# A change to a kernel

A Trainium2 kernel in raw Bass. Each change is traced through the code before it is run; then its result is given, and at the end why.

## The inputs

From the reference program:

~~~python
D_MODEL = 1024
BATCH = 1
SEQ = 256
DEPTH = 1
DEC_BATCH = 8
DEC_SEQ = 8
PAST_LEN = 2048
PAGE_SIZE = 128
M_HEADS = 4
M_V = (2 * D_MODEL) // M_HEADS
M_QK = M_V // 2
M_QK_W = M_HEADS * M_QK
M_V_W = M_HEADS * M_V
S_INNER = 2 * D_MODEL
S_HEADDIM = 64
S_HEADS = S_INNER // S_HEADDIM
S_GROUPS = 4
S_HPG = S_HEADS // S_GROUPS
S_STATE = 128
S_CONV_CH = S_INNER + 2 * S_GROUPS * S_STATE
CONV_W = 4
D_FF = 2816
CHUNK = 128
EPS = 1e-6
N_MOD = 9
SPLITS = (M_QK_W, M_QK_W, M_V_W, M_V_W, M_HEADS, M_HEADS, S_INNER, S_CONV_CH, S_HEADS, D_MODEL, D_MODEL)
IN_W = 2 * M_QK_W + 2 * M_V_W + 2 * M_HEADS + S_INNER + S_CONV_CH + S_HEADS + 2 * D_MODEL
kernel_name = 'hybrid_mlstm_ssd_macaron_adaln_step'
~~~

The reference program's inputs, by name, type and shape:

~~~text
x_prompt: float32 [1, 256, 1024]
x_sample: float32 [8, 8, 1024]
c_prompt: float32 [1, 1024]
c_sample: float32 [8, 1024]
state_mlstm_C: float32 [1, 8, 4, 256, 512]
state_mlstm_n: float32 [1, 8, 4, 256]
state_mlstm_m: float32 [1, 8, 4]
state_mlstm_conv: float32 [1, 8, 3, 2048]
state_ssm: float32 [1, 8, 32, 64, 128]
state_ssm_conv: float32 [1, 8, 3, 3072]
ada_w: float32 [1, 1024, 9216]
ada_b: float32 [1, 9216]
norm_ff1: float32 [1, 1024]
ff1_w1: float32 [1, 1024, 2816]
ff1_w3: float32 [1, 1024, 2816]
ff1_w2: float32 [1, 2816, 1024]
norm_mix: float32 [1, 1024]
w_in: float32 [1, 1024, 13352]
m_conv_w: float32 [1, 4, 2048]
m_conv_b: float32 [1, 2048]
m_if_b: float32 [1, 8]
m_head_g: float32 [1, 2048]
w_pa: float32 [1, 2048, 1024]
s_conv_w: float32 [1, 4, 3072]
s_conv_b: float32 [1, 3072]
s_dt_bias: float32 [1, 32]
s_A_log: float32 [1, 32]
s_D: float32 [1, 32]
s_norm_g: float32 [1, 2048]
w_pb: float32 [1, 2048, 1024]
w_out: float32 [1, 1024, 1024]
norm_ff2: float32 [1, 1024]
ff2_w1: float32 [1, 1024, 2816]
ff2_w3: float32 [1, 1024, 2816]
ff2_w2: float32 [1, 2816, 1024]
final_norm: float32 [1024]
~~~

## The kernel

This version passes the check below. Parts that the changes do not touch are left out, as marked.

~~~python
import concourse.bass as bass
from concourse import mybir
from contextlib import ExitStack
FP32 = mybir.dt.float32
F32R = mybir.dt.float32r
ACT = mybir.ActivationFunctionType
ALU = mybir.AluOpType
AX = mybir.AxisListType
D = 1024
TP, SB, ST = 256, 8, 8
TS = SB * ST
T = TP + TS
KD = D // 128
DFF = 2816
KF = DFF // 128
NSEQ = 1 + SB
NMOD = 9
MH, DV, DK = 4, 512, 256
SH, SG, SN = 32, 4, 128
XCH = 2048
# ... lines 21 to 23 left out
HIST = 3
PADW = HIST + TP + SB * (HIST + ST)
# ... lines 26 to 32 stand in the diff
        self.name, self.parts, self.kc, self.per_panel, self.gu, self.split = name, parts, kc, per_panel, gu, split
# ... lines 34 to 40 stand in the diff
        return (self.g0 + q // self.per_panel) % SLOTS
    def arrivals(self, i, q):
        return i * (16 * self.gp // SLOTS) + 16 * ((self.g0 + q // self.per_panel) // SLOTS + 1)
    def unit(self, i, q):
        return i * self.gu + (self.u0 + q)
    def split_no(self, i, q):
        return i * self.gu + (self.s0 + q)
    def bank(self, q):
        return (self.t0 + q // self.parts) % 4
    def bank_use(self, i, q):
        return i * (self.gt // 4) + (self.t0 + q // self.parts) // 4
    def own(self, i, q):
        return i * self.gt + q // self.parts
def walk(eng, seg, late, now=None, chain=None, per=0, lag=0):
    base = chain.n if chain else 0
    def step(i, q):
        if now:
            now(i, q)
        if isinstance(i, int) and i * seg.gu + q < lag:
            return
        if chain:
            chain.n = base + (i * (seg.gu * per) + (q - lag) * per)
        late(i + (q - lag) // seg.gu, (q - lag) % seg.gu)
# ... lines 64 to 81 left out
class Chain:
    def __init__(self, eng, sem):
        self.eng, self.sem, self.n = eng, sem, 0
    def link(self, ins):
        self.inc(ins)
        self.settle()
# ... lines 88 to 91 left out
        self.eng.wait_ge(self.sem, self.n)
def build(nc, io, out):
# ... lines 94 to 104 stand in the diff
            n = (p + 1) * seg.per_panel
            panel_free.append((seg.split, (split_unit if seg.split else unit) + n))
        if seg.split:
# ... lines 108 to 111 left out
    with ctx:
        def sb(name, shape, dtype=FP32):
            return ctx.enter_context(nc.sbuf_tensor(name, shape, dtype))
# ... lines 115 to 132 left out
        par = sb("par", [128, 336])
# ... lines 134 to 141 left out
        eps_col = sb("eps_col", [128, 1])
        sp2 = sb("sp2", [128, 3, SH])
# ... lines 144 to 151 stand in the diff
        hist = sb("hist", [128, 40, SB * HIST])
        tails = sb("tails", [128, 40, HIST * (1 + SB)])
# ... lines 154 to 162 left out
        mean_var = sb("mean_var", [128, 3, 2])
        coef = sb("coef", [128, 3, 2])
# ... lines 165 to 171 stand in the diff
            for s in shape:
                n *= s
            used[0] = max(used[0], off + n)
            assert off + n <= ARENA, off + n
            v = arena[:, off:off + n]
            if len(shape) == 2:
                v = v.rearrange("p (a b) -> p a b", b=shape[1])
# ... lines 179 to 207 stand in the diff
        t1 = part(3072, DV)
# ... lines 209 to 236 stand in the diff
        slot_in = [sem(f"slot_in{s}") for s in range(SLOTS)]
        unit_done = sem("unit_done")
# ... lines 239 to 245 stand in the diff
            norm_coef hn_ready hn_turned hn_read tail_tr tail_cp xt_mm xt_read bt_mm bt_read cb_mm cb_read
            lastx_mm lastx_read decx_ready hd_mm hd_rhs hd_mm2 hd_read cb_bc t_ready w_exp w_ready y_mm y_read xw_ready
            ph_mm ph_copied hmask_ready ht_mm ht_read up_mm up_done yi_mm yi_read yi_tr yi_add gsq_ready gss_done
            grs_ready gnorm_done fin_ready fin_tr fin_cp pad_zero merged act_chain dve_chain pool_chain""".split()
        S = {n: sem(n) for n in names}
        state_in = [sem(f"state_in{h}") for h in range(MH)]
        ssm_in = [sem(f"ssm_in{r}") for r in range(2)]
        state_out = [sem(f"state_out{h}") for h in range(MH)]
        small_out = sem("small_out")
        tail_sent = [sem(f"tail_sent{h}") for h in range(2)]
# ... lines 256 to 260 left out
        def panel_source(name, p):
# ... lines 262 to 267 left out
            off = IN_OFF["q" if name == "qk" else name]
# ... lines 269 to 271 left out
        def cbuf(h):
            return cb[:, h, :].rearrange("p (d v) -> p d v", v=DV)
        def h_of(ap, b):
# ... lines 275 to 280 stand in the diff
            rows = [
                (pk[0:72, 0, :], io["ada_b"][0].rearrange("(r p) -> r p", p=128)),
# ... lines 283 to 311 left out
            def load(seg, i, q):
# ... lines 313 to 316 left out
                if not isinstance(i, int):
                    if seg.split:
                        sp_.wait_ge(S["lo_done"], i * seg.gu + (seg.s0 + (k - SLOTS + 1) * seg.per_panel))
                    else:
                        sp_.wait_ge(unit_done, i * seg.gu + (seg.u0 + (k - SLOTS + 1) * seg.per_panel))
                elif seg.g0 + seg.gp * i + k >= SLOTS:
                    split, n = panel_free[seg.g0 + seg.gp * i + k - SLOTS]
                    sp_.wait_ge(S["lo_done"] if split else unit_done, n)
                if seg.name in ("up1", "up2"):
                    which = ("ff1_" if seg.name == "up1" else "ff2_") + ("w1" if k % 2 == 0 else "w3")
                    src = io[which][0].rearrange("(k p) n -> p k n", p=128)[:, :, bass.ds(i * 512 + (k // 2) * 256, 256)]
                elif seg.name in ("down1", "down2"):
                    w2 = io["ff1_w2" if seg.name == "down1" else "ff2_w2"][0].rearrange("(e k p) n -> e p k n", p=128, e=2)
# ... lines 330 to 339 stand in the diff
                    for h in range(MH):
                        sp_.wait_ge(state_out[h], b * 16)
                        sp_.dma_start(cbuf(h), c_of(io["state_mlstm_C"], b, h)).then_inc(state_in[h], 16)
            def load_segment(seg):
                def step(i, q):
                    if seg.name == "mo" and isinstance(i, int) and i == 1 and q == 0:
                        memory_loads()
                    load(seg, i, q)
# ... lines 348 to 351 left out
        def _(pool):
# ... lines 353 to 384 left out
            def conv_side(seg, first, padded):
                def step(i, q):
                    r = q % 4
                    c = seg.own(i, q) + first
                    r2 = padded[:, r, TP + HIST:].rearrange("p (b w) -> p b w", w=HIST + ST)
                    if not isinstance(i, int) or seg.gu * i + q >= 4:
                        pool.wait_ge(S["conv_done"], c - 3)
                    nc.gpsimd.tensor_copy(r2[:, :, 0:HIST], hist[:, bass.ds(c, 1), :].rearrange("p o (b w) -> p (o b) w", w=HIST))\
                        .then_inc(S["hist_put"], 1)
                    pool.wait_ge(bank_free[seg.bank(q)], seg.bank_use(i, q) + 1)
                    ch.inc(nc.gpsimd.tensor_copy(tails[:, bass.ds(c, 1), 0:HIST], padded[:, r:r + 1, TP:TP + HIST]))
                    nc.gpsimd.tensor_copy(tails[:, bass.ds(c, 1), HIST:].rearrange("p o (b w) -> p (o b) w", w=HIST),
                                          r2[:, :, ST:]).then_inc(S["tails_saved"], 1)
                    pool.wait_ge(S["tails_saved"], c + 1)
# ... lines 399 to 402 left out
            nc.gpsimd.memset(pad[:, :, 0:HIST], 0.0).then_inc(S["pad_zero"], 1)
            pool.wait_ge(S["pad_zero"], 1)
            ch.link(nc.gpsimd.memset(kwm[64:128, :, :], 0.0))
            nc.gpsimd.memset(v_tok[64:128, 2, :], 0.0).then_inc(S["rows_zero"], 1)
            pool.wait_ge(S["rows_zero"], 1)
            conv_side(segs["qk"], 0, pad)
            def send_tails(first, tiles, prompt, sample, count0):
                for r in range(tiles // 4):
# ... lines 411 to 418 stand in the diff
                for h in range(MH):
                    pool.wait_ge(S["c_updated"], b * MH + (h + 1))
                    pool.dma_start(c_of(out["s_C"], b, h), cbuf(h)).then_inc(state_out[h], 16)
            for h in range(MH):
                pool.wait_ge(S["pc_copied"], 2 * (h + 1))
                pool.dma_start(c_of(out["p_C"], 0, h), cbuf(h)).then_inc(state_out[h], 16)
            pool.wait_ge(S["ws_ready"], 1)
            pool.dma_start(out["p_m"][0], sm[0:1, 6, 4:8]).then_inc(small_out, 16)
            pool.dma_start(out["s_m"].rearrange("o b h -> o (b h)"), sm[0:1, 11, 0:32]).then_inc(small_out, 16)
# ... lines 428 to 442 stand in the diff
                pool.dma_start(hbuf(r), h_of(io["state_ssm"], r)).then_inc(ssm_in[r], 16)
            with pool.Fori(0, SB // 2 - 1) as i:
                for r in range(2):
                    pool.wait_ge(S["up_done"], i * 8 + 4 * (r + 1))
                    pool.dma_start(h_of(out["s_ssm"], i * 2 + r), hbuf(r)).then_inc(state_out[r], 16)
                    pool.wait_ge(state_out[r], i * 16 + (16 * (SB + 1) + 16))
                    pool.dma_start(hbuf(r), h_of(io["state_ssm"], i * 2 + (r + 2))).then_inc(ssm_in[r], 16)
            for r in range(2):
                pool.wait_ge(S["up_done"], (SB // 2 - 1) * 8 + 4 * (r + 1))
                pool.dma_start(h_of(out["s_ssm"], SB - 2 + r), hbuf(r)).then_inc(state_out[r], 16)
# ... lines 453 to 458 left out
            pool.wait_ge(small_out, 7 * 16)
            pool.wait_ge(row_sent, 16)
            for r in range(2):
                pool.wait_ge(tail_sent[r], 5 * 32)
            for h in range(MH):
                pool.wait_ge(state_out[h], 16 * (SB + 1) + (16 * (SB // 2) if h < 2 else 0))
        @block.tensor
        def _(pe):
            def turn(dst, src, rows):
# ... lines 468 to 496 stand in the diff
                walk(pe, seg, step)
            def settle_banks(seg):
                for b in range(4):
                    pe.wait_ge(bank_free[b], (seg.t0 + seg.tiles) // 4)
# ... lines 501 to 533 left out
            ada = segs["ada"]
# ... lines 535 to 543 left out
            def ada_step(i, k):
# ... lines 545 to 552 left out
                ins.then_inc(unit_done, 1)
# ... lines 554 to 559 left out
            pe.wait_ge(S["mod_read"], ada.tiles)
# ... lines 561 to 568 stand in the diff
                ins = mm(aux[1][0:40, 0:T], gate_w[:, kc, :], u_t[:, kc, :], kc == 0, kc == KD - 1)
# ... lines 570 to 576 left out
            vs = segs["v"]
            def turn_v(i, q):
                r = q % 4
                x = aux[r % 2]
                pe.wait_ge(bank_free[vs.bank(q)], vs.bank_use(i, q) + 1)
                if not isinstance(i, int) or vs.gu * i + q >= 2:
                    pe.wait_ge(S["v_copied"], vs.own(i, q) - 1)
# ... lines 584 to 590 stand in the diff
                    n = count0 + r
                    x = aux[3 if count0 == 0 else n % 2]
                    if n > 0 and count0 == 0:
                        pe.wait_ge(S["tail_cp"], n)
                    if count0 and r >= 2:
                        pe.wait_ge(S["tail_cp"], n - 1)
# ... lines 597 to 703 left out
            for h in range(MH):
# ... lines 705 to 710 left out
                mm(banks[2][0:64, :], st_s[0:64, h, 384:448], v_tok[0:64, 2, v_h]).then_inc(S["num_mm"], 1)
                if h > 0:
                    turn_head(h - 1)
# ... lines 714 to 721 stand in the diff
            turn_tails(16, 24, 4)
            pe.wait_ge(S["conv_silu"], 40)
            for n in range(12):
# ... lines 725 to 728 left out
                for j in range(4):
                    src = xbc_t[:, 4 * gr + j, c * 128:min(T, (c + 1) * 128)]
                    dst = b[:, j * 128:(j + 1) * 128] if c < 2 else b[0:64, j * 128:(j + 1) * 128]
                    ins = turn(dst, src, 128)
                ins.then_inc(S["xt_mm"], 1)
            for c in range(3):
# ... lines 735 to 737 left out
                for j in range(4):
                    src = xbc_t[:, 16 + j, c * 128:min(T, (c + 1) * 128)]
                    dst = x[:, j * 128:(j + 1) * 128] if c < 2 else x[0:64, j * 128:(j + 1) * 128]
# ... lines 741 to 800 left out
            def ssm_step(i, r, first, last=False):
# ... lines 802 to 819 left out
                for gr in range(SG):
                    pe.wait_ge(S["ht_read"], b * 4 + (gr + 1))
                    o = slice(64 * (gr % 2), 64 * (gr % 2) + 64)
                    ins = mm(banks[gr // 2][o, :], cm[:, r, gr * TS:(gr + 1) * TS], h_t[:, gr * 512:(gr + 1) * 512], first, last)
# ... lines 824 to 830 stand in the diff
                ssm_step(i, 0, False)
# ... lines 832 to 843 left out
            pe.wait_ge(S["yi_add"], SG)
# ... lines 845 to 849 left out
                ins.then_inc(S["gss_done"], 1)
# ... lines 851 to 865 stand in the diff
                rows = 128 if c < 2 else 64
# ... lines 867 to 875 left out
        def _(act):
            ch = Chain(act, S["act_chain"])
            def copy(dst, src, scale=1.0):
                return nc.scalar.activation(dst, src, ACT.Copy, scale=scale)
# ... lines 880 to 902 left out
            ada = segs["ada"]
            def ada_row(i, k):
                p, b = ada.own(i, k), ada.bank(k)
                act.wait_ge(unit_done, ada.unit(i, k) + 1)
                if not isinstance(i, int) or 4 * i + k >= 2:
                    act.wait_ge(S["mod_turned"], p - 1)
                copy(mod_row[k % 2][:, :], banks[b][:, 0:256]).then_inc(bank_free[b], 1)
            walk(act, ada, ada_row)
            root(0)
            def u_high(n):
                act.wait_ge(S["u_ready"], n + 1)
# ... lines 914 to 929 stand in the diff
                        return
# ... lines 931 to 941 stand in the diff
            u_high(1)
# ... lines 943 to 945 left out
            def conv(seg, first, padded, accs, dst):
                def silu(i, q):
                    c = seg.own(i, q)
                    a = accs[:, q % 4, :]
                    act.wait_ge(S["conv_done"], c + (first + 1))
# ... lines 951 to 953 left out
                def step(i, q):
                    b, r, c = seg.bank(q), q % 4, seg.own(i, q)
                    act.wait_ge(unit_done, seg.unit(i, q) + 1)
                    if not isinstance(i, int) or seg.gu * i + q >= 4:
                        act.wait_ge(S["conv_done"], c + (first - 3))
                        act.wait_ge(S["tails_saved"], c + (first - 3))
                    elif q == 0:
                        act.wait_ge(S["pad_zero"], 1 if first == 0 else 2)
                    copy(padded[:, r, HIST:HIST + TP], banks[b][:, 0:TP])
                    copy(padded[:, r, HIST + TP:].rearrange("p (b w) -> p b w", w=HIST + ST)[:, :, HIST:],
                         sequences(banks[b][:, TP:T])).then_inc(bank_free[b], 1)
                    if not isinstance(i, int) or i + q > 0:
                        silu(i + (q - 1) // seg.gu, (q - 1) % seg.gu)
# ... lines 967 to 972 left out
            vs = segs["v"]
            def v_row(i, q):
                b, r = vs.bank(q), q % 4
                act.wait_ge(unit_done, vs.unit(i, q) + 1)
                if not isinstance(i, int) or vs.gu * i + q >= 4:
                    act.wait_ge(S["v_turned"], vs.own(i, q) - 3)
                copy(v_tmp[:, r, :], banks[b][:, 0:T]).then_inc(bank_free[b], 1)
            act.wait_ge(S["conv_silu"], 16)
            walk(act, vs, v_row, high(vs), None, 0, LAG)
            def copy_tails(first_round, rounds):
                for n in range(first_round, first_round + rounds):
                    x = aux[3 if n < 4 else n % 2]
# ... lines 985 to 991 stand in the diff
                for c, (lo, hi, n) in enumerate(((0, 128, 128), (128, 384, 128), (384, 448, 64))):
                    ch.inc(nc.scalar.activation(dm[0:n, h, lo:hi], dm[0:n, h, lo:hi], ACT.Exp, bias=sm[0:n, 5, 12 + 4 * c + h:13 + 4 * c + h]))
# ... lines 994 to 998 left out
            for r in range(2):
                act.wait_ge(tail_sent[r], 64)
# ... lines 1001 to 1032 left out
            def gate(seg, func, count0, tmp, dst=None):
                def step(i, q):
                    b, r = seg.bank(q), q % 4
                    act.wait_ge(unit_done, seg.unit(i, q) + 1)
                    if dst is None:
                        if not isinstance(i, int) or seg.gu * i + q >= 4 or count0:
                            act.wait_ge(S["gate_used"], seg.own(i, q) + (count0 - 3))
                        o = tmp[:, r:r + 1, :]
                    else:
                        o = dst[:, bass.ds(seg.own(i, q), 1), :]
                    nc.scalar.activation(o, banks[b][:, None, 0:T], func).then_inc(bank_free[b], 1)
# ... lines 1044 to 1055 stand in the diff
                n = 128 if c < 2 else 64
                act.wait_ge(S["bt_mm"], c + 1)
                copy(bt[0:n, c, :], aux[c][0:n, :]).then_inc(S["bt_read"], 1)
# ... lines 1059 to 1083 left out
            for gr in range(SG):
                act.wait_ge(S["gate_used"], 32)
                if gr == 0:
                    for r in range(2):
                        act.wait_ge(state_out[r], 16 * (SB + 1) + 16 * (SB // 2))
# ... lines 1089 to 1092 left out
            for gr in range(SG):
                act.wait_ge(S["gss_done"], gr + 1)
# ... lines 1095 to 1105 stand in the diff
            for n in range(6):
                c, half = divmod(n, 2)
                rows = 128 if c < 2 else 64
                act.wait_ge(S["fin_tr"], n + 1)
                copy(y_rows[0:rows, c, half * 512:(half + 1) * 512], aux[1 + n % 2][0:rows, :]).then_inc(S["fin_cp"], 1)
        @block.vector
        def _(dve):
# ... lines 1113 to 1121 left out
            ada = segs["ada"]
# ... lines 1123 to 1137 left out
            def modulated(n, shift, scale, norm_col):
# ... lines 1139 to 1145 left out
                ch.link(V.tensor_tensor(samples(u_t), samples(u_t), per_token(gain), ALU.mult))
                V.tensor_tensor(samples(u_t), samples(u_t), per_token(mod_of(shift)), ALU.add).then_inc(S["u_ready"], 1)
                dve.wait_ge(S["u_hi_ready"], n + 1)
# ... lines 1149 to 1161 stand in the diff
                        return
# ... lines 1163 to 1171 stand in the diff
                def step(i, q):
                    if q % seg.parts != seg.parts - 1:
                        return
                    kc, b = seg.own(i, q), seg.bank(q)
                    r = q // seg.parts % 4
                    ch.n = base + kc
                    dve.wait_ge(unit_done, seg.unit(i, q) + 1)
                    x1 = x_t[:, bass.ds(kc, 1), 0:TP]
                    ch.inc(V.scalar_tensor_tensor(out=x1, in0=banks[b][:, None, 0:TP], scalar=half_g[:, bass.ds(kc, 1), 0:1].rearrange("p a b -> p (a b)"),
                                                  in1=x1, op0=ALU.mult, op1=ALU.add))
                    V.tensor_tensor(sequences(res_tmp[:, r, :]), sequences(banks[b][:, TP:T]),
                                    half_g[:, bass.ds(kc, 1), 1:NSEQ].rearrange("p o b -> p (o b)").unsqueeze(2).to_broadcast([128, SB, ST]),
                                    ALU.mult).then_inc(bank_free[b], 1)
                    dve.wait_ge(bank_free[b], seg.bank_use(i, q) + 1)
# ... lines 1186 to 1192 stand in the diff
            residual(segs["down1"], 2, 0.5, 0)
            modulated(1, 3, 4, 80)
            def conv(seg, first, padded, accs, b_col, w_col, tiles):
                def step(i, q):
                    r, c = q % 4, seg.own(i, q)
                    dve.wait_ge(bank_free[seg.bank(q)], seg.bank_use(i, q) + 1)
                    dve.wait_ge(S["hist_put"], c + (first + 1))
                    if not isinstance(i, int) or seg.gu * i + q >= 4:
                        dve.wait_ge(S["conv_silu"], c + (first - 3))
                    a, p = accs[:, r, 0:CONVW], padded[:, r, :]
                    ch.link(V.tensor_scalar(a, p[:, 0:CONVW], par[:, bass.ds(c + w_col, 1)], par[:, bass.ds(c + b_col, 1)], ALU.mult, ALU.add))
                    for tap in (1, 2):
                        ch.link(V.scalar_tensor_tensor(out=a, in0=p[:, tap:tap + CONVW], scalar=par[:, bass.ds(c + (w_col + tap * tiles), 1)],
                                                       in1=a, op0=ALU.mult, op1=ALU.add))
                    V.scalar_tensor_tensor(out=a, in0=p[:, 3:3 + CONVW], scalar=par[:, bass.ds(c + (w_col + 3 * tiles), 1)],
                                           in1=a, op0=ALU.mult, op1=ALU.add).then_inc(S["conv_done"], 1)
# ... lines 1209 to 1218 left out
            vs = segs["v"]
# ... lines 1220 to 1224 left out
                V.tensor_copy(v_tok[0:64, 2:3, bass.ds(c * 128, 128)], x[0:64, None, 256:384]).then_inc(S["v_copied"], 1)
# ... lines 1226 to 1289 left out
            for c in range(8):
                h, b = c // 2, banks[c % 4]
                dve.wait_ge(S["kt_mm"], c + 1)
                for blk, n in ((0, 128), (1, 128), (2, 64)):
                    ins = V.tensor_scalar(kw[0:n, blk, c * 128:(c + 1) * 128], b[0:n, blk * 128:(blk + 1) * 128],
                                          sm[0:n, 10, 4 * blk + h:4 * blk + h + 1], None, ALU.mult)
# ... lines 1296 to 1301 stand in the diff
                            n_t[:, :, :].unsqueeze(3).to_broadcast([128, 8, SB, ST]), ALU.mult).then_inc(S["qn_prod"], 1)
# ... lines 1303 to 1308 left out
            V.tensor_tensor(n_t[:, :, :], n_t[:, :, :], banks[0][:, 8:72].rearrange("p (c b) -> p c b", b=SB), ALU.add).then_inc(S["n_new"], 1)
# ... lines 1310 to 1333 left out
            base = ch.n
# ... lines 1335 to 1342 left out
            for h in range(MH):
# ... lines 1344 to 1357 left out
                V.tensor_scalar(coef[:, :, 0], coef[:, :, 0], EPS, None, ALU.add).then_inc(S["var_ready"], 1)
                dve.wait_ge(S["std_ready"], h + 1)
                ch.link(V.reciprocal(coef[:, :, 0], coef[:, :, 0]))
# ... lines 1361 to 1380 stand in the diff
                rows = 128 if c < 2 else 64
                dve.wait_ge(S["xt_mm"], n + 1)
                V.tensor_tensor(xd[0:rows, c, gr * 512:(gr + 1) * 512].rearrange("p (e q) -> p e q", q=64),
                                banks[n % 4][0:rows, :].rearrange("p (e q) -> p e q", q=64),
                                sp[0:rows, c, 4 + 8 * gr:12 + 8 * gr].unsqueeze(2).to_broadcast([rows, 8, 64]), ALU.mult).then_inc(S["xt_read"], 1)
# ... lines 1386 to 1462 left out
            base = ch.n
# ... lines 1464 to 1481 left out
            for gr in range(SG):
                dve.wait_ge(S["yi_tr"], gr + 1)
                y4 = xbc_t[:, 4 * gr:4 * gr + 4, TP:T]
# ... lines 1485 to 1513 stand in the diff
            residual(segs["down2"], 8, 0.5, 2 * KD)
# ... lines 1515 to 1526 left out
def kernel(**inputs):
# ... lines 1528 to 1532 left out
    for name, a in inputs.items():
        a = np.ascontiguousarray(a)
        arrays[f"in_{name}"] = a
        io[name] = nc.dram_tensor(f"in_{name}", a.shape, mybir.dt.from_np(a.dtype), kind="ExternalInput").ap()
# ... lines 1537 to 1541 left out
~~~

## The check

Each version is built for the chip and then run in the instruction-level simulator with its race detector on. The run must end, and the outputs must be finite and agree with the reference within bounds. A version can fail by a data race, a semaphore race, a deadlock, NaN or inf, wrong values, a read of memory that it has not written, or a refusal by the build. The simulator fills memory that was never written with NaN and refuses most reads of bytes that still belong to an earlier tile. The race detector takes semaphore waits and drains, with what follows from them, as order. Queue order serves between TensorE's matmuls and transposes, except in the row-tile case below; on another engine it does not order a compute instruction's write after an earlier compute instruction's read, whatever the distance. It also counts as data races, when nothing orders them, two engines on one PSUM bank and 32-partition quadrant, reads included; two matmuls from different row tiles of one tiling mode into one bank and quadrant; and two Pool instructions in which different Q7 cores both read or both write the same 16 partitions, the cores being counted from each operand's start partition. A wait on an engine's compute instruction covers its earlier compute instructions. Most reads of SBUF or PSUM bytes last written under another tensor's name are refused, padding included.

## Change 1, to the kernel above

~~~diff
--- before.py
+++ after.py
@@ -26,7 +26,7 @@
 CONVW = PADW - HIST
 SLOTS = 4
 LAG = 2
-ARENA = 25616
+ARENA = 24096
 IN_OFF = {"q": 0, "k": 1024, "v": 2048, "mo": 4096, "if": 6144, "z": 6152, "xbc": 8200, "dt": 11272, "ga": 11304, "gb": 12328}
 class Segment:
     def __init__(self, name, tiles, parts, kc, per_panel, gu, split, panel, unit, split_unit, tile):
@@ -34,7 +34,7 @@
         self.g0, self.u0, self.s0, self.t0 = panel, unit, split_unit, tile
         self.tiles, self.units = tiles, tiles * parts
         self.panels, self.gp, self.gt = self.units // per_panel, gu // per_panel, gu // parts
-        self.width = 256 if name == "ada" else 128 * per_panel
+        self.width, self.chunks = (256, kc) if parts == 1 else (128, kc * per_panel)
     def at(self, n):
         return divmod(n, self.gu)
     def slot(self, q):
@@ -94,11 +94,11 @@
     segs, panel, unit, split_unit, tile = {}, 0, 0, 0, 0
     panel_free, split_units = [], []
     for name, *shape in (
-        ("ada", NMOD * D // 256, 1, KD, 1, 4, False), ("up1", 2 * KF, 1, KD, 2, 8, True), ("down1", KD, 2, KF // 2, 1, 8, False),
-        ("qk", 16, 1, KD, 2, 8, True), ("v", 16, 1, KD, 2, 8, True), ("mo", 16, 1, KD, 2, 8, True), ("pa", KD, 1, 16, 1, 4, False),
+        ("ada", NMOD * D // 256, 1, KD, 1, 4, False), ("up1", 2 * KF, 1, KD, 2, 8, True), ("down1", KD, 2, KF // 2, 1, 8, True),
+        ("qk", 16, 1, KD, 2, 8, True), ("v", 16, 1, KD, 2, 8, True), ("mo", 16, 1, KD, 2, 8, True), ("pa", KD, 2, 8, 2, 8, True),
         ("xbc", 24, 1, KD, 2, 8, True), ("z", 16, 1, KD, 2, 8, True), ("ga", KD, 1, KD, 2, 8, True), ("gb", KD, 1, KD, 2, 8, True),
-        ("pb", KD, 1, 16, 1, 4, False), ("out", KD, 1, KD, 2, 8, False), ("up2", 2 * KF, 1, KD, 2, 8, True),
-        ("down2", KD, 2, KF // 2, 1, 8, False),
+        ("pb", KD, 2, 8, 2, 8, True), ("out", KD, 1, KD, 2, 8, True), ("up2", 2 * KF, 1, KD, 2, 8, True),
+        ("down2", KD, 2, KF // 2, 1, 8, True),
     ):
         seg = segs[name] = Segment(name, *shape, panel, unit, split_unit, tile)
         for p in range(seg.panels):
@@ -144,8 +144,8 @@
         d_col = sb("d_col", [SH, 1])
         x_t = sb("x_t", [128, KD, T])
         u_hi, u_lo = (sb(n, [128, KD, T], F32R) for n in ("u_hi", "u_lo"))
-        w_hi = [sb(f"w_hi{r}", [128, KD, 128], F32R) for r in range(2)]
-        w_lo = [sb(f"w_lo{r}", [128, KD, 128], F32R) for r in range(2)]
+        w_hi = [sb(f"w_hi{r}", [128, KF // 2, 128], F32R) for r in range(2)]
+        w_lo = [sb(f"w_lo{r}", [128, KF // 2, 128], F32R) for r in range(2)]
         rs = sb("rs", [128, T])
         ring = [sb(f"ring{s}", [128, 2048]) for s in range(SLOTS)]
         res_tmp = sb("res_tmp", [128, 4, TS])
@@ -165,7 +165,14 @@
         hd_in = sb("hd_in", [SH, 16 * (SB + 1)])
         h_dec = sb("h_dec", [128, 16 * (SB + 1)])
         n_t = sb("n_t", [128, 8, SB])
-        arena = sb("arena", [128, ARENA])
+        with nc.sbuf_tensor("arena", [128, ARENA], FP32) as arena:
+            pass
+        def over(name, off, tiles):
+            with nc.sbuf_tensor(name + "_below", [128, max(off, 1)], FP32), nc.sbuf_tensor(name, [128, tiles, T], F32R) as at_off:
+                pass
+            with nc.sbuf_tensor(name + "_first", [128, tiles, T], F32R) as at_start:
+                pass
+            return at_off if off else at_start
         used = [0]
         def part(off, *shape):
             n = 1
@@ -179,29 +186,32 @@
             if len(shape) == 3:
                 v = v.rearrange("p (a b c) -> p a b c", b=shape[1], c=shape[2])
             return v
+        ff_hi, ff_lo = over("ff_hi", 4960, KF), over("ff_lo", 4960 + KF * T, KF)
+        y_hi, y_lo = over("y_hi", 7680, 16), over("y_lo", 7680 + 16 * T, 16)
+        m_hi, m_lo = over("m_hi", 0, KD), over("m_lo", KD * T, KD)
+        sb("arena_kept", [128, ARENA])
         pk = part(0, 3, 128)
         x_rows = part(384, 3, D)
         mh_rows = part(3456, 2048)
         sh_rows = part(5504, 3072)
         c_rows = part(8576, D)
         n_rows = part(9600, D)
-        c_t = part(10624, KD, 32)
-        mod_row = [part(11000 + 256 * r, 256) for r in range(2)]
+        c_t = part(22880, KD, 32)
+        mod_row = [part(23136 + 256 * r, 256) for r in range(2)]
         sq = part(20320, KD, T)
         u_t = part(20320, KD, T)
-        ff_h = part(12000, KF, T)
         ff_a = part(19040, 4, T)
         qk_t = part(0, 16, T)
         v_tok = part(5120, 3, 2048)
-        hm = part(11264, 16, T)
+        hm = part(17920, 16, T)
         kw = part(16384, 3, 1024)
         pad = part(19456, 4, PADW)
         acc = part(20844, 4, PADW)
         dm = part(14304, MH, 448)
         v_tmp = part(14304, 4, T)
-        cb = part(21520, MH, 2 * DV)
+        cb = part(20000, MH, 2 * DV)
         soft_a, soft_e, soft_l, soft_r = (part(16100 + 108 * r, 108) for r in range(4))
-        st_s = part(19456, MH, 448)
+        st_s = dm
         kwm = part(12952, MH, DK)
         num = part(0, 3, DV)
         num2 = part(1536, 3, DV)
@@ -209,28 +219,28 @@
         t2 = part(3584, DV)
         qm = part(11264, MH, 2, TS)
         xg = part(13976, T)
-        ya = part(23056, KD, T)
+        ya = part(21536, KD, T)
         xbc_t = part(0, 24, T)
         pad2 = part(7680, 4, PADW)
         acc2 = part(9068, 4, PADW)
-        xd = part(10444, 3, XCH)
-        bt = part(16588, 3, 512)
+        xd = part(9984, 3, XCH)
+        bt = part(16128, 3, 512)
         cbm = part(7680, SG, 448)
-        w_int = part(18124, 2, 4 * 448)
-        hb = part(10444, 2, 2048)
-        h_t = part(18124, 2048)
-        y_int = part(20172, 2, 512)
-        btm = part(21708, 2, 512)
+        w_int = part(17664, 2, 4 * 448)
+        hb = part(9984, 2, 2048)
+        h_t = part(17664, 2048)
+        y_int = part(19712, 2, 512)
+        btm = part(19712, 2, 512)
         cm = part(9472, 2, SG * TS)
         gate_tmp_m = part(4100, 4, T)
         gate_tmp = part(5120, 4, T)
-        g_root = part(20690, SG, T)
+        g_root = part(6400, SG, T)
         gsq = part(18124, 2, 4 * T)
-        acc_q = part(14304, 8, TS)
+        acc_q = part(19456, 8, TS)
         n_rows2 = part(11800, 1152)
         y_rows = part(0, 3, D)
-        merged_g = part(7680, KD, T)
-        tail_out = part(19916, 2, 512)
+        merged_g = part(18124, KD, T)
+        tail_out = [part(17664, 2, 512), part(11800, 2, 512)]
         banks = [ctx.enter_context(nc.psum_tensor(f"bank{b}", [128, 512], FP32)) for b in range(4)]
         aux4 = ctx.enter_context(nc.psum_tensor("aux4", [128, 4, 512], FP32))
         aux = [aux4[:, b, :] for b in range(4)]
@@ -239,7 +249,7 @@
         bank_free = [sem(f"bank_free{b}") for b in range(4)]
         names = """params_in consts_made rows_clean packs_turned packs_read c_silu c_turned c_read x_turned x_read
             hist_turned hist_read mod_turned mod_read hi_done lo_done sq_ready sumsq_done root_ready u_ready u_hi_ready u_lo_ready res_done
-            hist_put tails_saved rows_zero conv_done conv_silu v_turned v_copied gate_used
+            hist_put tails_saved rows_zero h_split y_split conv_done conv_silu v_turned v_copied gate_used
             gate_mm gate_lin gate_tr sp_abs sp_exp al_ready cum_mm g_ready gb_mm mt_ready wtok_ready qk_mm s_ready
             st_mm st_copied bmx_ready last_mm ws_arg ws_exp ws_ready kt_mm kt_read qn_prod n_mm n_new n_tr n_row n_out
             masks_ready state_mm c_updated pc_mm pc_copied num_mm num_copied t1_ready num_whole var_ready std_ready
@@ -275,6 +285,10 @@
             return ap[0, bass.ds(b, 1)].rearrange("o (t e) q n -> (e q) (o t) n", e=2)
         def hbuf(r):
             return hb[:, r, :].rearrange("p (t n) -> p t n", n=SN)
+        def panel_part(seg, q):
+            j = q % seg.per_panel
+            w = ring[seg.slot(q)][:, 0:seg.chunks * seg.width].rearrange("p (k n) -> p k n", n=seg.width)
+            return w[:, :, j * 128:(j + 1) * 128] if seg.parts == 1 else w[:, j * seg.kc:(j + 1) * seg.kc, :]
         block = ctx.enter_context(nc.Block())
         @block.sync
         def _(sp_):
@@ -330,10 +344,11 @@
                     src = w2[k % 2][:, :, bass.ds(i * 512 + (k // 2) * 128, 128)]
                 else:
                     src = panel_source(seg.name, i * seg.gp + k)
-                dst = ring[s][:, 0:seg.kc * seg.width].rearrange("p (k n) -> p k n", n=seg.width)
+                dst = ring[s][:, 0:seg.chunks * seg.width].rearrange("p (k n) -> p k n", n=seg.width)
                 sp_.dma_start(dst, src).then_inc(slot_in[s], 16)
             def memory_loads():
                 sp_.wait_ge(S["conv_silu"], 16)
+                sp_.wait_ge(S["tails_saved"], 16)
                 for h in range(MH):
                     sp_.dma_start(cbuf(h), c_of(io["state_mlstm_C"], 0, h)).then_inc(state_in[h], 16)
                 with sp_.Fori(1, SB) as b:
@@ -411,8 +426,8 @@
                     n = count0 + r
                     pool.wait_ge(S["tail_cp"], n + 1)
                     cols = slice(r * 512, (r + 1) * 512)
-                    pool.dma_start(prompt[0, 0][:, cols], tail_out[0:HIST, n % 2, :]).then_inc(tail_sent[n % 2], 16)
-                    pool.dma_start(sample[0].rearrange("b j c -> (b j) c")[:, cols], tail_out[HIST:27, n % 2, :])\
+                    pool.dma_start(prompt[0, 0][:, cols], tail_out[n < 4][0:HIST, n % 2, :]).then_inc(tail_sent[n % 2], 16)
+                    pool.dma_start(sample[0].rearrange("b j c -> (b j) c")[:, cols], tail_out[n < 4][HIST:27, n % 2, :])\
                         .then_inc(tail_sent[n % 2], 16)
             send_tails(0, 16, out["p_mconv"], out["s_mconv"], 0)
             with pool.Fori(0, SB) as b:
@@ -428,15 +443,15 @@
             pool.wait_ge(S["n_row"], 2)
             pool.dma_start(out["p_n"][0, 0].rearrange("h (d p) -> (h d) p", p=128), n_rows2[0:8, 1024:1152]).then_inc(small_out, 16)
             pool.dma_start(out["s_n"][0].rearrange("b h d -> b (h d)"), n_rows2[0:8, 0:1024]).then_inc(small_out, 16)
-            pool.wait_ge(S["hn_read"], 16)
+            pool.wait_ge(unit_done, segs["xbc"].u0)
             nc.gpsimd.memset(pad2[:, :, 0:HIST], 0.0).then_inc(S["pad_zero"], 1)
             conv_side(segs["xbc"], 16, pad2)
-            for h in range(MH):
-                pool.wait_ge(state_out[h], 16 * (SB + 1))
-            ch.link(nc.gpsimd.memset(btm[64:128, :, :], 0.0))
+            pool.wait_ge(S["conv_silu"], 40)
             nc.gpsimd.memset(xd[64:128, 2, :], 0.0).then_inc(S["rows_zero"], 1)
             pool.wait_ge(S["rows_zero"], 2)
             send_tails(16, 24, out["p_sconv"], out["s_sconv"], 4)
+            pool.wait_ge(S["y_mm"], 16)
+            nc.gpsimd.memset(btm[64:128, :, :], 0.0).then_inc(S["rows_zero"], 1)
             pool.wait_ge(S["ph_copied"], 4)
             pool.dma_start(h_of(out["p_ssm"], 0), h_t.rearrange("p (t n) -> p t n", n=SN)).then_inc(row_sent, 16)
             for r in range(2):
@@ -468,29 +483,21 @@
                 return nc.tensor.transpose(dst, src, ident[0:rows, 0:rows])
             def mm(dst, lhs, rhs, first=True, last=True):
                 return nc.tensor.matmul(dst, lhs, rhs, start=first, stop=last)
-            def dense(seg, src=None, after=None):
+            def dense(seg, high=u_hi, low=u_lo, after=None):
                 def step(i, q):
                     bank = banks[seg.bank(q)][:, 0:T]
-                    part_no = q % seg.parts
+                    part_no, r = q % seg.parts, (seg.s0 + q) % 2
+                    rows = range(part_no * seg.kc, (part_no + 1) * seg.kc)
                     if part_no == 0:
                         pe.wait_ge(bank_free[seg.bank(q)], seg.bank_use(i, q))
-                    if seg.split:
-                        r = (seg.s0 + q) % 2
-                        pe.wait_ge(S["hi_done"], seg.split_no(i, q) + 1)
-                        for kc in range(KD):
-                            mm(bank, w_hi[r][:, kc, :], u_hi[:, kc, :], kc == 0, False)
-                        for kc in range(KD):
-                            mm(bank, w_hi[r][:, kc, :], u_lo[:, kc, :], False, False)
-                        pe.wait_ge(S["lo_done"], seg.split_no(i, q) + 1)
-                        for kc in range(KD):
-                            ins = mm(bank, w_lo[r][:, kc, :], u_hi[:, kc, :], False, kc == KD - 1)
-                    else:
-                        w = ring[seg.slot(q)][:, 0:seg.kc * seg.width].rearrange("p (k n) -> p k n", n=seg.width)
-                        j = q % seg.per_panel
-                        pe.wait_ge(slot_in[seg.slot(q)], seg.arrivals(i, q))
-                        for kc in range(seg.kc):
-                            ins = mm(bank, w[:, kc, j * 128:(j + 1) * 128], src[:, part_no * seg.kc + kc, :],
-                                     part_no == 0 and kc == 0, part_no == seg.parts - 1 and kc == seg.kc - 1)
+                    pe.wait_ge(S["hi_done"], seg.split_no(i, q) + 1)
+                    for kc, row in enumerate(rows):
+                        mm(bank, w_hi[r][:, kc, :], high[:, row, :], row == 0, False)
+                    for kc, row in enumerate(rows):
+                        mm(bank, w_hi[r][:, kc, :], low[:, row, :], False, False)
+                    pe.wait_ge(S["lo_done"], seg.split_no(i, q) + 1)
+                    for kc, row in enumerate(rows):
+                        ins = mm(bank, w_lo[r][:, kc, :], high[:, row, :], False, row == seg.parts * seg.kc - 1)
                     ins.then_inc(unit_done, 1)
                     if after and (not isinstance(i, int) or i + q > 0):
                         after(i + (q - 1) // seg.gu, (q - 1) % seg.gu)
@@ -561,8 +568,8 @@
             sum_squares(0)
             pe.wait_ge(S["u_lo_ready"], 1)
             dense(segs["up1"])
-            settle_banks(segs["up1"])
-            dense(segs["down1"], ff_h)
+            pe.wait_ge(S["h_split"], KF)
+            dense(segs["down1"], ff_hi, ff_lo)
             sum_squares(1)
             pe.wait_ge(S["u_ready"], 2)
             for kc in range(KD):
@@ -584,7 +591,7 @@
                 turn(x[:, 0:128], v_tmp[:, r, 0:128], 128)
                 turn(x[:, 128:256], v_tmp[:, r, 128:256], 128)
                 turn(x[0:64, 256:384], v_tmp[:, r, 256:320], 128).then_inc(S["v_turned"], 1)
-            dense(vs, None, turn_v)
+            dense(vs, after=turn_v)
             turn_v(*vs.at(vs.units - 1))
             def turn_tails(first, tiles, count0):
                 for r in range(tiles // 4):
@@ -714,8 +721,8 @@
             turn_head(MH - 1)
             pe.wait_ge(S["num_whole"], MH)
             dense(segs["mo"])
-            pe.wait_ge(S["gate_used"], 16)
-            dense(segs["pa"], hm)
+            pe.wait_ge(S["y_split"], 16)
+            dense(segs["pa"], y_hi, y_lo)
             dense(segs["xbc"])
             settle_banks(segs["xbc"])
             pe.wait_ge(S["tails_saved"], 40)
@@ -824,7 +831,7 @@
                 ins.then_inc(S["yi_mm"], 1)
             pe.wait_ge(S["ph_copied"], 4)
             pe.wait_ge(row_sent, 16)
-            pe.wait_ge(S["rows_zero"], 2)
+            pe.wait_ge(S["rows_zero"], 3)
             ssm_step(0, 0, True)
             ssm_step(0, 1, False)
             with pe.Fori(1, SB // 2 - 1) as i:
@@ -851,15 +858,15 @@
             dense(segs["ga"])
             dense(segs["gb"])
             pe.wait_ge(S["gnorm_done"], 16)
-            dense(segs["pb"], xbc_t)
+            dense(segs["pb"], y_hi, y_lo)
             settle_banks(segs["pb"])
             pe.wait_ge(S["merged"], KD)
-            dense(segs["out"], ya)
+            dense(segs["out"], m_hi, m_lo)
             sum_squares(2)
             pe.wait_ge(S["u_lo_ready"], 3)
             dense(segs["up2"])
-            settle_banks(segs["up2"])
-            dense(segs["down2"], ff_h)
+            pe.wait_ge(S["h_split"], 2 * KF)
+            dense(segs["down2"], ff_hi, ff_lo)
             sum_squares(3)
             pe.wait_ge(S["fin_ready"], 1)
             for c in range(3):
@@ -914,16 +921,15 @@
                 nc.scalar.activation(u_hi[:, :, :], u_t[:, :, :], ACT.Copy).then_inc(S["u_hi_ready"], 1)
             def high(seg):
                 def step(i, q):
-                    r, j = (seg.s0 + q) % 2, q % 2
+                    r = (seg.s0 + q) % 2
                     act.wait_ge(slot_in[seg.slot(q)], seg.arrivals(i, q))
                     if not isinstance(i, int):
                         act.wait_ge(unit_done, seg.unit(i, q) - 1)
                     elif seg.split_no(i, q) >= 2:
                         act.wait_ge(unit_done, split_units[seg.split_no(i, q) - 2] + 1)
-                    w = ring[seg.slot(q)][:, :].rearrange("p (k n) -> p k n", n=256)
-                    nc.scalar.activation(w_hi[r][:, :, :], w[:, :, j * 128:(j + 1) * 128], ACT.Copy).then_inc(S["hi_done"], 1)
+                    nc.scalar.activation(w_hi[r][:, 0:seg.kc, :], panel_part(seg, q), ACT.Copy).then_inc(S["hi_done"], 1)
                 return step
-            def up(seg):
+            def up(seg, before):
                 def step(i, q):
                     k, j = divmod(q, 2)
                     if k % 2:
@@ -931,11 +937,12 @@
                     b = seg.bank(q)
                     act.wait_ge(unit_done, seg.unit(i, q) + 1)
                     if not isinstance(i, int) or i > 0:
-                        act.wait_ge(bank_free[seg.bank(q + 2)], seg.bank_use(i, q + 2) - 1)
+                        act.wait_ge(S["h_split"], i * 4 + (before + k + j - 3))
                     nc.scalar.activation(ff_a[:, k + j, :], banks[b][:, 0:T], ACT.Silu).then_inc(bank_free[b], 1)
                 walk(act, seg, step, high(seg), None, 0, LAG)
             u_high(0)
-            up(segs["up1"])
+            up(segs["up1"], 0)
+            walk(act, segs["down1"], high(segs["down1"]))
             act.wait_ge(S["res_done"], KD)
             square(1)
             root(1)
@@ -985,7 +992,7 @@
                     act.wait_ge(S["tail_tr"], n + 1)
                     if n >= 2:
                         act.wait_ge(tail_sent[n % 2], 32 * (n // 2))
-                    copy(tail_out[0:27, n % 2, :], x[0:27, :]).then_inc(S["tail_cp"], 1)
+                    copy(tail_out[n < 4][0:27, n % 2, :], x[0:27, :]).then_inc(S["tail_cp"], 1)
             copy_tails(0, 4)
             act.wait_ge(S["mt_ready"], 1)
             for h in range(MH):
@@ -1044,12 +1051,14 @@
                 walk(act, seg, step, high(seg), None, 0, LAG)
             gate(segs["mo"], ACT.Sigmoid, 0, gate_tmp_m)
             def pa_row(i, q):
+                if q % 2 == 0:
+                    return
                 b = segs["pa"].bank(q)
                 act.wait_ge(unit_done, segs["pa"].unit(i, q) + 1)
                 copy(ya[:, bass.ds(segs["pa"].own(i, q), 1), :], banks[b][:, None, 0:T]).then_inc(bank_free[b], 1)
             for h in range(MH):
                 act.wait_ge(state_out[h], 16 * (SB + 1))
-            walk(act, segs["pa"], pa_row)
+            walk(act, segs["pa"], pa_row, high(segs["pa"]), None, 0, LAG)
             conv(segs["xbc"], 16, pad2, acc2, xbc_t)
             copy_tails(4, 6)
             for c in range(3):
@@ -1095,11 +1104,14 @@
                 nc.scalar.activation(g_root[:, gr, :], aux[gr][:, 0:T], ACT.Sqrt, bias=eps_col[:, 0:1], scale=1.0 / 512).then_inc(S["grs_ready"], 1)
             gate(segs["ga"], ACT.Sigmoid, 32, gate_tmp)
             gate(segs["gb"], ACT.Sigmoid, 40, None, merged_g)
+            for name in ("pb", "out"):
+                walk(act, segs[name], high(segs[name]))
             act.wait_ge(S["res_done"], 2 * KD)
             square(2)
             root(2)
             u_high(2)
-            up(segs["up2"])
+            up(segs["up2"], KF)
+            walk(act, segs["down2"], high(segs["down2"]))
             act.wait_ge(S["res_done"], 3 * KD)
             square(3)
             root(3)
@@ -1149,13 +1161,17 @@
                 V.tensor_tensor(u_lo[:, :, :], u_t[:, :, :], u_hi[:, :, :].bitcast(FP32), ALU.subtract).then_inc(S["u_lo_ready"], 1)
             def low(seg):
                 def step(i, q):
-                    r, j = (seg.s0 + q) % 2, q % 2
+                    r = (seg.s0 + q) % 2
                     dve.wait_ge(S["hi_done"], seg.split_no(i, q) + 1)
-                    w = ring[seg.slot(q)][:, :].rearrange("p (k n) -> p k n", n=256)
-                    V.tensor_tensor(w_lo[r][:, :, :], w[:, :, j * 128:(j + 1) * 128], w_hi[r][:, :, :].bitcast(FP32), ALU.subtract)\
+                    V.tensor_tensor(w_lo[r][:, 0:seg.kc, :], panel_part(seg, q), w_hi[r][:, 0:seg.kc, :].bitcast(FP32), ALU.subtract)\
                         .then_inc(S["lo_done"], 1)
                 return step
+            def halves(high, low, c, src, signal):
+                hi, lo = high[:, bass.ds(c, 1), :], low[:, bass.ds(c, 1), :]
+                ch.link(V.tensor_copy(hi, src))
+                V.tensor_tensor(lo, src, hi.bitcast(FP32), ALU.subtract).then_inc(S[signal], 1)
             def up(seg):
+                base = ch.n
                 def step(i, q):
                     k, j = divmod(q, 2)
                     if k % 2 == 0:
@@ -1163,9 +1179,13 @@
                     b = seg.bank(q)
                     dve.wait_ge(bank_free[seg.bank(q - 2)], seg.bank_use(i, q - 2) + 1)
                     dve.wait_ge(unit_done, seg.unit(i, q) + 1)
-                    V.tensor_tensor(ff_h[:, bass.ds(i * 4 + (k - 1 + j), 1), :], banks[b][:, None, 0:T], ff_a[:, k - 1 + j:k + j, :], ALU.mult)\
-                        .then_inc(bank_free[b], 1)
+                    a = ff_a[:, k - 1 + j:k + j, :]
+                    V.tensor_tensor(a, banks[b][:, None, 0:T], a, ALU.mult).then_inc(bank_free[b], 1)
+                    dve.wait_ge(bank_free[b], seg.bank_use(i, q) + 1)
+                    ch.n = base + i * 4 + (k - 1 + j)
+                    halves(ff_hi, ff_lo, i * 4 + (k - 1 + j), a, "h_split")
                 walk(dve, seg, step, low(seg), None, 0, LAG)
+                ch.n = base + KF
             def residual(seg, gate_mod, factor, count0):
                 ch.link(V.tensor_scalar(half_g[:, :, :], mod_of(gate_mod), factor, None, ALU.mult))
                 base = ch.n
@@ -1186,7 +1206,7 @@
                     x2 = x_t[:, bass.ds(kc, 1), TP:T]
                     V.tensor_tensor(x2, x2, res_tmp[:, r:r + 1, :], ALU.add).then_inc(S["res_done"], 1)
                     dve.wait_ge(S["res_done"], kc + (count0 + 1))
-                walk(dve, seg, step)
+                walk(dve, seg, step, low(seg), None, 0, LAG)
                 ch.n = base + seg.tiles
             modulated(0, 0, 1, 72)
             up(segs["up1"])
@@ -1296,6 +1316,7 @@
                     if blk < 2:
                         ch.inc(ins)
                 ins.then_inc(S["kt_read"], 1)
+            dve.wait_ge(S["tails_saved"], 16)
             dve.wait_ge(S["st_mm"], MH)
             V.tensor_tensor(acc_q[:, :, :].rearrange("p k (b t) -> p k b t", t=ST),
                             qk_t[:, 0:8, TP:T].rearrange("p k (b t) -> p k b t", t=ST),
@@ -1361,20 +1382,26 @@
                 ch.link(V.tensor_tensor(coef[:, :, 0], coef[:, :, 0], rd, ALU.mult))
                 V.scalar_tensor_tensor(out=coef[:, :, 1], in0=mean_var[:, :, 0], scalar=-1.0, in1=coef[:, :, 0], op0=ALU.mult, op1=ALU.mult)\
                     .then_inc(S["norm_coef"], 1)
-                if h == 0:
-                    dve.wait_ge(small_out, 64)
+                if h == 1:
+                    for m in range(MH):
+                        dve.wait_ge(state_out[m], 16 * (SB + 1))
                 for j in range(4):
                     c = 4 * h + j
                     dve.wait_ge(S["hn_turned"], c + 1)
                     V.tensor_scalar(hm[:, c, :], aux[h][:, 0:T], par[:, 184 + c:185 + c], None, ALU.mult).then_inc(S["hn_read"], 1)
-            def gated(seg, dst, tmp):
+            def gated(seg, dst, tmp, split=False, now=None):
                 def step(i, q):
                     dve.wait_ge(bank_free[seg.bank(q)], seg.bank_use(i, q) + 1)
-                    c = dst[:, bass.ds(seg.own(i, q), 1), :]
+                    own = seg.own(i, q)
+                    c = dst[:, bass.ds(own, 1), :]
                     V.tensor_tensor(c, c, tmp[:, q % 4:q % 4 + 1, :], ALU.mult).then_inc(S["gate_used"], 1)
-                walk(dve, seg, step, low(seg), None, 0, LAG)
+                    if split:
+                        dve.wait_ge(S["gate_used"], own + 1)
+                        halves(y_hi, y_lo, own, c, "y_split")
+                walk(dve, seg, step, now or low(seg), *((ch, 1) if split else (None, 0)), LAG)
             dve.wait_ge(S["hn_read"], 16)
-            gated(segs["mo"], hm, gate_tmp_m)
+            dve.wait_ge(small_out, 64)
+            gated(segs["mo"], hm, gate_tmp_m, split=True)
             conv(segs["xbc"], 16, pad2, acc2, 216, 240, 24)
             for n in range(12):
                 gr, c = divmod(n, 3)
@@ -1485,29 +1512,40 @@
                 V.tensor_tensor(y4, y4, aux[gr][:, 0:4 * TS].rearrange("p (c t) -> p c t", t=TS), ALU.add).then_inc(S["yi_add"], 1)
             dve.wait_ge(S["yi_add"], SG)
             gated(segs["z"], xbc_t, gate_tmp)
-            for gr in range(SG):
-                dve.wait_ge(S["grs_ready"], gr + 1)
-                ch.link(V.reciprocal(g_root[:, gr, :], g_root[:, gr, :]))
-                for j in range(4):
-                    c = 4 * gr + j
-                    V.scalar_tensor_tensor(out=xbc_t[:, c, :], in0=xbc_t[:, c, :], scalar=par[:, 200 + c:201 + c], in1=g_root[:, gr, :], op0=ALU.mult, op1=ALU.mult)\
-                        .then_inc(S["gnorm_done"], 1)
-            gated(segs["ga"], ya, gate_tmp)
-            walk(dve, segs["gb"], low(segs["gb"]))
+            for r in range(2):
+                dve.wait_ge(state_out[r], 16 * (SB + 1) + 16 * (SB // 2))
+            def low_and_norm(seg, first):
+                low_of = low(seg)
+                def step(i, q):
+                    low_of(i, q)
+                    c = first + q
+                    gr = c // 4
+                    if c % 4 == 0:
+                        dve.wait_ge(S["grs_ready"], gr + 1)
+                        ch.link(V.reciprocal(g_root[:, gr, :], g_root[:, gr, :]))
+                    ch.link(V.scalar_tensor_tensor(out=xbc_t[:, c, :], in0=xbc_t[:, c, :], scalar=par[:, 200 + c:201 + c], in1=g_root[:, gr, :], op0=ALU.mult, op1=ALU.mult))
+                    halves(y_hi, y_lo, c, xbc_t[:, c:c + 1, :], "gnorm_done")
+                return step
+            gated(segs["ga"], ya, gate_tmp, now=low_and_norm(segs["ga"], 0))
+            walk(dve, segs["gb"], low_and_norm(segs["gb"], 8))
+            dve.wait_ge(S["gnorm_done"], 16)
             def merge(i, q):
                 seg = segs["pb"]
+                if q % 2 == 0:
+                    return
                 b, c = seg.bank(q), seg.own(i, q)
                 dve.wait_ge(unit_done, seg.unit(i, q) + 1)
                 g1 = merged_g[:, bass.ds(c, 1), :]
                 V.tensor_tensor(g1, g1, banks[b][:, None, 0:T], ALU.mult).then_inc(bank_free[b], 1)
                 dve.wait_ge(bank_free[b], seg.bank_use(i, q) + 1)
                 y1 = ya[:, bass.ds(c, 1), :]
-                V.tensor_tensor(y1, y1, g1, ALU.add).then_inc(S["merged"], 1)
+                ch.link(V.tensor_tensor(y1, y1, g1, ALU.add))
+                halves(m_hi, m_lo, c, y1, "merged")
             gb = segs["gb"]
             for b in range(4):
                 dve.wait_ge(bank_free[b], (gb.t0 + gb.tiles) // 4)
             dve.wait_ge(S["gate_used"], 40)
-            walk(dve, segs["pb"], merge)
+            walk(dve, segs["pb"], merge, low(segs["pb"]), None, 0, LAG)
             residual(segs["out"], 5, 1.0, KD)
             modulated(2, 6, 7, 88)
             up(segs["up2"])
~~~

### Trace

1. The diff, hunk by hunk.
- `ARENA` 24096; `Segment` gains `chunks`.
- `down1`, `pa`, `pb`, `out`, `down2` become split. `pa`/`pb` become 2 parts, kc 8, per_panel 2, gu 8.
- `w_hi`/`w_lo` grow to 11 chunks.
- The arena is opened and released. `over` places F32R tensors `ff_*`, `y_*`, `m_*` on it, and `arena_kept` reserves it.
- Many parts move, `st_s = dm`, and `tail_out` gets two places.
- New semaphores are `h_split` and `y_split`; `panel_part` is new.
- SP gains `tails_saved` 16. Pool waits change around `pad2`, `xd`, `btm`.
- PE: `dense` is always split, with new gates before down and pa.
- ACT: `high` walks, and `up` waits on `h_split`.
- DVE: `halves`, `low_and_norm`, `merge`, and waits on `small_out` and `state_out`.

2. Ring geometry. For up, `chunks` 8 × `width` 256 = 2048. For down, 11 × 128 = 1408. For pa, 16 × 128 = 2048. All fit `ring` at 2048. pa: 16 units, 8 panels, gp 4, gt 4. Panel index `i * seg.gp + k` runs 0..7, one 128-column panel each. For part 1, `w[:, 8:16, :]` pairs with rows 8..15 of `y_hi`. The start flag is `row == 0` and the stop flag is row 15 (21 for down), so part 1 accumulates.

3. Space. The arena loses 1520 × 4 = 6080 B and the weight buffers gain 4 × 3 × 128 × 4 = 6144 B, net +64 B. Several tensors are in omitted lines, so the total cannot be formed. The largest part end is `cb` 20000 + 4096 = 24096, equal to `ARENA`. `ya` also ends at 24096.

4. Placement by `over`. 4960 × 4 = 19840 = 620 × 32, 12000 × 4 = 1500 × 32, 7680 × 4 and 12800 × 4 are also multiples of 32, so no padding shifts them. `m_hi` with offset 0 returns `at_start`. Extents: ff 4960..12000..19040, y 7680..12800..17920, m 0..2560..5120.

5. Does `ff_hi` overwrite row packs still wanted? It covers the end of `mh_rows` through `n_rows` (4960..10624). DVE writes it after `unit_done` of up1 units, and the PE transposes of those packs appear to precede ada. Those lines are left out. `c_t` and `mod_row` moved above 22880, clear of `ff_a` and `sq`.

6. up, first trips. DVE multiplies in place into `ff_a`, waits `bank_free` at use + 1, then `halves` links the hi copy and subtracts. q = 2,3,6,7 give indices 0..3, so `ch.n = base + i*4 + ...` advances once per tile, and 44 units give 22 = KF. ACT slot reuse at i=1, k+j=0 waits `h_split` ≥ 1, exactly the previous user. At i=5, k+j=1 it waits 18, tile 17 done. up2 adds KF. PE waits KF and 2*KF. The order is complete.

7. Weight buffers. `high` of unit n waits for unit n−2. `low` waits `hi_done`, and PE waits `lo_done`. In `residual`, low(q) goes before step(q−2), so PE can finish q−2. ACT needs unit n−2 and the panel's `slot_in`. No cycle appears. `split_units` is filled in omitted lines.

8. The mLSTM arena. `cb` covers `pad` and `acc`. SP waits `conv_silu` 16 (acc read, and DVE's pad reads before it) and the new `tails_saved` 16 (Pool reads). `acc_q` 19456..19968 lies on `pad`; DVE has the same new wait. `tail_out` for n<4 is 11800..12824, under later `n_rows2`; ACT's `tail_sent` ≥ 64 remains. `st_s = dm` holds 14304..16096, now free of `acc_q` and `hm`. The product itself is left out; one elementwise instruction that writes over its own input at the same index is harmless.

9. `hm` 17920..23040. Head 0 is 17920..19200, on `kw` blocks 1 and 2. DVE waits `hn_turned`, a PE instruction after the state work, and a wait covers earlier PE reads. Head 1 reaches 20480, into `cb` at 20000; `if h == 1` waits all `state_out` ≥ 144, which are prompt and sample stores. The value after these stores is 16*9 = 144, so it is reachable.

10. mo split. y covers `n_rows2`; `small_out` 64 stands before it. It covers `v_tok`, `st_s`, `kwm`; all PE reads precede `hn_turned` 16. `gate_used` own+1 orders the product before `halves`. One link per unit matches `(ch, 1)`. PE waits `y_split` 16. ACT writes `ya` 21536 onto `hm` only after a pa unit, so after every `hm` read.

11. The SSD arena. `pad2` (7680) lies on `y_hi`. Pool now waits `unit_done` ≥ xbc.u0, so pa reads are done. ACT waits `pad_zero` 2. `xd` 9984 overlaps `acc2` up to 10456; the xd memset waits `conv_silu` 40, and DVE writes after `xt_mm`, behind PE's same wait.

12. `btm` and `y_int` share 19712..20736 and lie on `w_int` slot 1. Pool's memset waits `y_mm` 16 and PE waits `rows_zero` 3. `y_int` is filled after `yi_mm`, behind the last `btm` matmul. Would `y_mm` reach 16? Its increments, and the writer of `btm` rows 0..63, are left out.

13. `tail_out` for n≥4 moves from 19916, the start of old `w_int[1]`, to 17664, the start of `w_int[0]`. Were the waits for its DMA reads placed before slot 0 or only before slot 1? The line is left out. This stays open.

14. Normalisation. `g_root` 6400..7680 is on chunks 20..23, used up by then. y writes cover `hb`; the new `state_out` waits of 144 + 64 precede them. ga gives c 0..7 and gb 8..15. Reciprocal, product and hi copy are each linked, in one unrolled iteration. `merged_g` 18124 lies on `gsq`; ACT writes it after `gss_done` 4.

15. merge. m lies on `xbc_t` 0..5120; `gnorm_done` 16 comes first. `merge` links twice with no chain base. Is pb a device loop? For `mo`, also 16 units at gu 8, the code tests `isinstance(i, int) and i == 1`, so both trips are Python-unrolled and `ch.n` counts truly. PE waits `merged` KD, which the lo subtract raises.

16. Up2 reuses 4960.. over `m_lo` (to 5120). DVE reaches it after `residual(out)`, which waited for every out unit, so those reads have ended.

17. Weighing. No printed line shows a fault. The riskiest printed access is `hm` over `cb`, closed by the `state_out` waits at `h == 1`. Residual risk lies in the `tail_out`/`w_int[0]` overlap, a possible race, and in the unseen space total. The forecast is a pass.

Verdict before the run: it passes the check (chance of passing: 71 in 100).

### Result

The version deadlocked.

~~~text
DeadlockException: Deadlock detected!
simulate(): machine quiescent with 56 timeline(s) still parked — deadlock:
  core 0 I-11716: parked on SemWait { wait: SyncWait { sync_type: semaphore, id: 123, ant_name: Some("hi_done"), wait_mode: sem_ge_imm, wait_value: Some(125), wait_reg: None }, receive_overhead_ns: 7 }
  core 0 I-307: parked on SemWait { wait: SyncWait { sync_type: semaphore, id: 124, ant_name: Some("lo_done"), wait_mode: sem_ge_imm, wait_value: Some(110), wait_reg: None }, receive_overhead_ns: 0 }
  core 0 I-4235: parked on SemWait { wait: SyncWait { sync_type: semaphore, id: 124, ant_name: Some("lo_done"), wait_mode: sem_ge_imm, wait_value: Some(109), wait_reg: None }, receive_overhead_ns: 29 }
[cut]
~~~

## Trying a fix

The printed part of the message shows three parked waits; the rest is cut. Counting split units in table order, `up1` takes 0 to 43, `down1` 44 to 59, `qk`, `v` and `mo` run to 107, `pa` takes 108 to 123 and `xbc` starts at 124. So `lo_done` 109 matches PE at the first `pa` unit, `lo_done` 110 SP waiting to refill the first `pa` panel, and `hi_done` 125 DVE in `low` of `xbc`. The change made `pa` split and gave ACT `high(segs["pa"])`, but DVE goes from `gated(segs["mo"], ...)` straight to `conv(segs["xbc"], ...)`. Nobody raises `lo_done` for `pa`. The repair must supply its 16 low halves between those two calls. The other newly split segments get theirs through `residual` and the `pb` walk.

~~~diff
--- before.py
+++ after.py
@@ -1403,4 +1403,5 @@
             dve.wait_ge(small_out, 64)
             gated(segs["mo"], hm, gate_tmp_m, split=True)
+            walk(dve, segs["pa"], low(segs["pa"]))
             conv(segs["xbc"], 16, pad2, acc2, 216, 240, 24)
             for n in range(12):
~~~

DVE now raises `lo_done` from 108 to 124 before `xbc`. Each `low` needs only `hi_done`, for which ACT waits on the unit two back, so PE, ACT and DVE advance without a cycle, and that same wait protects `w_lo`. No tensor or semaphore is added. Later stages have not been reached: `tail_out` over `w_int` slot 0, `btm` over `y_int`, and the `pb` merge may still hide a race, since some waits there are left out. Chance of passing: 77 in 100.

The patched version passed the check.

The run confirms that the one missing DVE walk caused the deadlock, and no later fault stopped the simulated run; the patched version was not run on a chip. The patch cures the fault: it supplies the `pa` low halves that `dense` multiplies. It gives up no part of the change, and no order beyond the need is added, since PE finishes `pa` before `xbc` anyway. No other printed place lacks such a walk. The `low` walk of `xbc`, where `hi_done` 125 places DVE, stands in left-out lines; that DVE waits there follows from the count and from PE being parked at `lo_done` 109.

## Why change 1 failed

The rule comes from the code: `dense` takes both halves of every weight unit, and `lo_done` rises only in `low`, so each split segment needs a `low` walk on DVE in segment order. Before the change `pa` was not split: `dense` waited on `slot_in`, which SP's loads raise, and read the ring directly, so DVE had nothing to supply. A chip would hang too, since an unsatisfiable semaphore wait is what the Trainium skill's page on debugging hangs names first among kernel-level causes.

The trace in hindsight. Step 7 is the failure. It stated "`low` waits `hi_done`, and PE waits `lo_done`" and "No cycle appears", but of the newly split segments it tested only those that `residual` serves: `down1`, `out` and `down2`. A wait without a producer needs no cycle to deadlock. Step 10 treated the halves of `hm` and ACT's `ya` write for `pa`, and never asked who produces the low half of `pa`'s weights.

The printed code answered it. In the diff, `conv(segs["xbc"], ...)` stands as context directly after `gated(segs["mo"], ...)`, while `residual` and the `merge` walk each gain a `low` argument.

Step 17's "No printed line shows a fault" is therefore false. The `tail_out` overlap suspected in step 13 is not what failed, and the patched version passed without altering it.

To carry over. When a flag makes a segment wait on per-unit semaphores from several engines, list each segment whose flag changed and find its producer walk on every one of those engines, in segment order. Then compare the running unit count with the first value waited for.
